# A change to a kernel

A Trainium2 kernel in raw Bass for eight cores. Each change is traced through the code before it is run; then its result is given, and at the end why.

## The inputs

From the reference program:

~~~python
D_MODEL = 1024
BATCH = 8
SEQ = 2048
DEPTH = 1
DEC_BATCH = 128
DEC_SEQ = 4
PAST_LEN = 16384
PAGE_SIZE = 128
N_META = 16
MIX_W = D_MODEL
POOL_W = MIX_W // 2
CONV_W = MIX_W - POOL_W
POOL_WINDOWS = (2, 4, 8, 16)
N_POOL_GROUPS = len(POOL_WINDOWS)
POOL_GC = POOL_W // N_POOL_GROUPS
POOL_BUF = max(POOL_WINDOWS) - 1
CONV_K = 3
D_FF = 2816
EPS = 1e-6
kernel_name = "hybrid_pool_shortconv_convffn_step"
def setup_inputs(seed: int = 0) -> dict:
    key = jax.random.key(seed)
    ks = jax.random.split(key, 20)
    n = jax.random.normal
    f32 = jnp.float32
    return {
        "x_prompt": n(ks[0], (BATCH, SEQ, D_MODEL), f32),
        "x_sample": n(ks[1], (DEC_BATCH, DEC_SEQ, D_MODEL), f32),
        "state_pool": n(ks[2], (DEPTH, DEC_BATCH, POOL_BUF, POOL_W), f32),
        "state_conv": n(ks[3], (DEPTH, DEC_BATCH, CONV_K - 1, CONV_W), f32),
        "state_ffn": n(ks[4], (DEPTH, DEC_BATCH, CONV_K - 1, 2 * D_FF), f32),
        "meta_tokens": n(ks[5], (N_META, D_MODEL), f32),
        "norm_mix": 1.0 + 0.05 * n(ks[6], (DEPTH, D_MODEL), f32),
        "w_in": n(ks[7], (DEPTH, D_MODEL, POOL_W + 3 * CONV_W), f32) * D_MODEL ** -0.5,
        "w_pool": n(ks[8], (DEPTH, N_POOL_GROUPS, POOL_GC, POOL_GC), f32) * POOL_GC ** -0.5,
        "pool_scale": 1.0 + 0.1 * n(ks[9], (DEPTH, POOL_W), f32),
        "conv_w": n(ks[10], (DEPTH, CONV_K, CONV_W), f32) * CONV_K ** -0.5,
        "w_out": n(ks[11], (DEPTH, MIX_W, D_MODEL), f32) * MIX_W ** -0.5,
        "norm_ffn": 1.0 + 0.05 * n(ks[12], (DEPTH, D_MODEL), f32),
        "w_up": n(ks[13], (DEPTH, D_MODEL, 2 * D_FF), f32) * D_MODEL ** -0.5,
        "ffn_conv_w": n(ks[14], (DEPTH, CONV_K, 2 * D_FF), f32) * CONV_K ** -0.5,
        "ffn_conv_b": 0.02 * n(ks[15], (DEPTH, 2 * D_FF), f32),
        "w_down": n(ks[16], (DEPTH, D_FF, D_MODEL), f32) * D_FF ** -0.5,
        "norm_final": 1.0 + 0.05 * n(ks[17], (D_MODEL,), f32),
    }
~~~

## The kernel

This version passes the check below. Parts that the changes do not touch are left out, as marked.

~~~python
from contextlib import ExitStack
import numpy as np
import concourse.bass as bass
import concourse.mybir as mybir
from concourse.bass_utils import run_bass_kernel_spmd
F32 = mybir.dt.float32
BF16 = mybir.dt.bfloat16
AF = mybir.ActivationFunctionType
ALU = mybir.AluOpType
D = 1024
NCORES = 8
SEQ = 2048
NMETA = 16
NSEQ = 16
DSEQ = 4
NPAD = 4
SOFF = NMETA + NPAD
NSM = SOFF + NSEQ * DSEQ
NQ = NSM // 4
DFF = 2816
NFF = 22
EPS = 1e-6
NST = 4
TW = 512
WINDOWS = (2, 4, 8, 16)
NSLOT = 8 + NFF
# ... lines 27 to 29 left out
NW = 4
NX = 5
C_G1, C_G2, C_PS, C_CW, C_FW, C_FB, NCST = 0, 8, 16, 20, 32, 164, 208
ENGS = ("pe", "act", "dve", "pool", "sp")
SAME_ENG_DIST = 1 << 30
class Op:
    __slots__ = ("eng", "fn", "deps", "dsem", "idx", "pos", "sig", "signal")
    def __init__(self, eng, fn, deps, dsem, idx):
        self.eng = eng
        self.fn = fn
        self.deps = deps
        self.dsem = dsem
        self.idx = idx
        self.pos = None
        self.sig = None
        self.signal = False
class Prog:
    def __init__(self):
        self.ops = []
        self.last_writer = {}
        self.readers = {}
    def op(self, eng, fn, reads=(), writes=(), dsem=None):
        deps = set()
        for k in reads:
            w = self.last_writer.get(k)
            if w is not None:
                deps.add(w)
        for k in writes:
            w = self.last_writer.get(k)
            if w is not None:
                deps.add(w)
            deps.update(self.readers.get(k, ()))
        idx = len(self.ops)
        self.ops.append(Op(eng, fn, deps, dsem, idx))
        for k in reads:
            self.readers.setdefault(k, []).append(idx)
        for k in writes:
            self.last_writer[k] = idx
            self.readers[k] = []
        return idx
    def emit(self, nc, final_wait_ops=()):
# ... lines 71 to 75 left out
        for o in ops:
            for d in o.deps:
# ... lines 78 to 80 left out
                elif p.eng != o.eng:
                    p.signal = True
                elif o.eng != "pe" and o.pos - p.pos <= SAME_ENG_DIST:
                    p.signal = True
        for d in final_wait_ops:
# ... lines 86 to 98 left out
        with ExitStack() as es:
            sems = {}
            for k in ["E_" + e for e in ENGS] + dsems:
                sems[k] = es.enter_context(nc.semaphore(k))
            block = es.enter_context(nc.Block())
            def run_stream(ename, eng):
                waited = {}
                for o in streams[ename]:
                    need = {}
                    for d in o.deps:
                        p = ops[d]
                        if p.sig is None:
                            continue
                        if p.dsem is None and p.eng == o.eng and (o.eng == "pe" or o.pos - p.pos > SAME_ENG_DIST):
                            continue
                        s, v = p.sig
# ... lines 115 to 121 left out
                    if o.sig is not None:
                        ins.then_inc(sems[o.sig[0]], 16 if o.dsem is not None else 1)
                if ename == "sp":
                    for d in final_wait_ops:
                        s, v = ops[d].sig
# ... lines 127 to 130 left out
            def _(e):
                run_stream("pe", e)
            @block.scalar
            def _(e):
                run_stream("act", e)
            @block.vector
            def _(e):
                run_stream("dve", e)
            @block.gpsimd
            def _(e):
                run_stream("pool", e)
            @block.sync
            def _(e):
                run_stream("sp", e)
def build_nc():
    nc = bass.Bass("TRN2", target_bir_lowering=False)
    def din(name, shape):
        return nc.dram_tensor(name, shape, F32, kind="ExternalInput").ap()
    def dout(name, shape):
        return nc.dram_tensor(name, shape, F32, kind="ExternalOutput").ap()
# ... lines 151 to 155 left out
    w_pool = din("w_pool", [128, 512])
    cst = din("cst", [128, NCST])
    gfin = din("gfin", [128, D])
    st_pool = din("st_pool", [128, 4 * NSEQ * 15])
# ... lines 160 to 169 left out
    P = Prog()
    finals = []
    with ExitStack() as es:
        def sb(name, shape, dt=F32):
            return es.enter_context(nc.sbuf_tensor(name, shape, dt))
        def psum(name, shape, dt=F32):
            return es.enter_context(nc.psum_tensor(name, shape, dt))
# ... lines 177 to 179 left out
        w_pool_sb = sb("w_pool_sb", [128, 4, 128], BF16)
        cst_sb = sb("cst_sb", [128, NCST])
        gfin_sb = sb("gfin_sb", [128, D])
        ident = sb("ident", [128, 128], BF16)
# ... lines 184 to 188 left out
        hbuf = [sb(f"hbuf{i}", [128, D], BF16) for i in range(3)]
        hT = sb("hT", [128, 8, TW], BF16)
        aT = sb("aT", [128, 8, TW], BF16)
        actT = sb("actT", [128, NFF, TW], BF16)
        sm_arena = sb("sm_arena", [128, 8 * D])
# ... lines 194 to 211 left out
        def sm_keys(lo, hi):
            out = []
            for a, b, ks in sm_parts:
                if a < hi and b > lo:
                    out += [k for k in ks if k not in out]
            return out
# ... lines 218 to 244 left out
        ARENA = 5 * 1028
        arena = sb("arena", [128, ARENA])
        off = 0
        def carve(n):
            nonlocal off
            v = arena[:, off:off + n]
            off += n
            return v
        U = [carve(527) for _ in range(2)]
        AB = [carve(527) for _ in range(2)]
        GC = [carve(512)]
        CV = [carve(514) for _ in range(2)]
        TT = [carve(512) for _ in range(2)]
# ... lines 258 to 263 left out
        G = [psum(f"G{i}", [128, TW]) for i in range(6)]
        TR = [psum(f"TR{i}", [128, 8, 128], BF16) for i in range(2)]
        TRF = [TR[i][:].rearrange("p a b -> p (a b)").bitcast(F32) for i in range(2)]
        NG = len(G)
# ... lines 268 to 272 left out
        def galloc(nref=1):
            assert gfree, "out of PSUM banks (program-order allocation)"
            i = gfree.pop(0)
            gref[i] = nref
            return i
        def gdone(i):
            gref[i] -= 1
            assert gref[i] >= 0
            if gref[i] == 0:
                gfree.append(i)
        def gk(g):
            return ("G", g)
        def gt(g):
            return ("Gt", g)
        def sub(g, k):
            return G[g][:, k * NSM:(k + 1) * NSM]
        S1T = ["arS1_dve", "arS1_pe", "arS1_pool"]
        S3T = ["arS3_act", "arS3_pool"]
        def cc(col):
            return cst_sb[:, col:col + 1]
        wslot += [sm_arena[:, r * D:(r + 1) * D].bitcast(BF16).rearrange("p (a b) -> p a b", b=256) for r in range(1, 8)]
        alias_keys = {NW + r - 1: sm_keys(r * D, (r + 1) * D) for r in range(1, 8)}
        alias_keys_x = sm_keys(0, D)
        x1 = [x1b[:, i, :] for i in range(4)] + [sm_arena[:, 0:D]]
        x1_first = [True]
        def xr_of(s, i):
            return (4 * s + i) % NX
        def load_x1(s, i):
            r = xr_of(s, i)
            r0 = (s * 4 + i) * 128
            extra = []
            if r == NX - 1 and x1_first[0]:
                x1_first[0] = False
                extra = alias_keys_x
            P.op("sp", lambda e: e.dma_start(out=x1[r], in_=xp[r0:r0 + 128, :]),
                 writes=[("x1", r)] + extra, dsem=f"D_x1_{r}")
        load_x1(0, 0)
        P.op("sp", lambda e: e.dma_start(out=cst_sb[:], in_=cst[:, :]), writes=["cst"], dsem="D_cst")
        for i in range(1, 4):
            load_x1(0, i)
        P.op("sp", lambda e: e.dma_start(out=xs_sb[0:NSM, :], in_=xsm[:, :]), writes=["xs"], dsem="D_xs")
        def load_states_s1():
            P.op("sp", lambda e: e.dma_start(out=stc_sb.rearrange("p a b c -> p (a b c)"), in_=st_conv[:, :]),
                 writes=[("stc", j) for j in range(4)], dsem="D_stc")
            P.op("sp", lambda e: e.dma_start(out=stp_sb.rearrange("p a b c -> p (a b c)"), in_=st_pool[:, :]),
                 reads=[("W", 1)], writes=[("stp", j) for j in range(4)], dsem="D_stp")
        def load_states_s3():
            P.op("sp", lambda e: e.dma_start(out=stf_sb.rearrange("p a b c -> p (a b c)"), in_=st_ffn[:, :]),
                 reads=[("aT", 5, 0)], writes=[("stf", c) for c in range(44)], dsem="D_stf")
        def load_gfin():
            P.op("sp", lambda e: e.dma_start(out=gfin_sb[:], in_=gfin[:, :]), writes=["gfin", ("smscr", 1), ("Um", 2), ("UsN", 2), ("UsH", 2)], dsem="D_gfin")
        def mk_consts(e):
            for g, w in enumerate(WINDOWS):
# ... lines 326 to 336 left out
        def mk_ident():
            t = gfin_sb[:, 0:128]
            P.op("pool", lambda e: e.memset(t, 0.0), writes=["gfin"])
            P.op("pool", lambda e: e.affine_select(out=t, in_=t, pattern=[[-1, 128]], compare_op=ALU.not_equal, fill=1.0,
                                                   base=0, channel_multiplier=1), reads=["gfin"], writes=["gfin"])
            P.op("pool", lambda e: e.tensor_copy(out=ident[:], in_=t), reads=["gfin"], writes=["ident"])
        wplan = [t for _ in range(NST) for t in range(NSLOT)]
        resident = []
        def res_dma(dst, src, key, name):
            resident.append((dst, src, key, name))
        for q in range(4):
            res_dma(w_out_sb[:, 2 * q:2 * q + 2, :].rearrange("p a b -> p (a b)"),
# ... lines 349 to 352 left out
        RES_AFTER = {3: (0, 1), 5: (2,), 7: (3,), 11: (4, 5, 6, 7, 8, 9, 10), 16: (11,), 20: (12,), 25: (13,),
                     29: (14,)}
        W_AFTER_X = {0: 0, 1: 2}
# ... lines 356 to 364 left out
        def pump(upto=None):
            while plan:
                kind, i = plan[-1]
                if upto is not None and kind == "w" and i >= upto:
                    return
                if kind == "r":
                    plan.pop()
                    dst, src, key, name = resident[i]
                    P.op("pool", lambda e, dst=dst, src=src: e.dma_start(out=dst, in_=src), writes=key, dsem=name)
                    continue
                if not free_slots:
                    return
                plan.pop()
                slot = free_slots.pop(0)
                slot_of[i] = slot
                extra = []
                if slot >= NW and slot not in alias_done:
                    alias_done.add(slot)
                    extra = alias_keys[slot]
                t = wplan[i]
                P.op("pool", lambda e, slot=slot, t=t: e.dma_start(
                    out=wslot[slot].rearrange("p a b -> p (a b)"), in_=w_str[t, :, :]),
                    reads=[("x1", W_AFTER_X[i])] if i in W_AFTER_X else [], writes=[("W", slot)] + extra, dsem=f"D_w{slot}")
        wuse = [0]
        def next_weights():
            wi = wuse[0]
            wuse[0] += 1
            return slot_of[wi]
        def release(slot):
            free_slots.append(slot)
            pump()
        def norm_stats(src, nrows, junk, junkkey, srckeys, power=False):
            n = nctr[0]
            nctr[0] += 1
            P.op("act", lambda e: e.activation(out=junk, in_=src, func=AF.Square, accum_out=ss_all[0:nrows, n:n + 1]),
                 reads=srckeys, writes=[("ss", n), junkkey])
            if power:
                P.op("pool", lambda e: e.tensor_scalar(out=rs_all[0:nrows, n:n + 1], in0=ss_all[0:nrows, n:n + 1],
                                                       scalar1=1.0 / D, scalar2=EPS, op0=ALU.mult, op1=ALU.add),
                     reads=[("ss", n)], writes=[("rs", n)])
                P.op("pool", lambda e: e.tensor_tensor(out=rs_all[0:nrows, n:n + 1], in0=rs_all[0:nrows, n:n + 1],
                                                       in1=mhalf[0:nrows, :], op=ALU.pow),
                     reads=[("rs", n), "mhalf"], writes=[("rs", n)])
                return n
            P.op("act", lambda e: e.activation(out=rs_all[0:nrows, n:n + 1], in_=ss_all[0:nrows, n:n + 1], func=AF.Sqrt,
                                               scale=1.0 / D, bias=epst[0:nrows, :]),
                 reads=[("ss", n), "epst"], writes=[("rs", n)])
            return n
        def norm_recip(n, nrows):
            P.op("dve", lambda e: e.reciprocal(out=rs_all[0:nrows, n:n + 1], in_=rs_all[0:nrows, n:n + 1]),
                 reads=[("rs", n)], writes=[("rs", n)])
        class Steps:
            def __init__(self, *fns):
                self.fns = list(fns)
            def step(self):
                self.fns.pop(0)()
            def __call__(self):
                while self.fns:
                    self.step()
        def norm_transpose(src, nrows, srckeys, hb, hk, dstT, col0, gcol, dstkeys, power=False):
            hbv = hb[0:nrows, :]
            n = norm_stats(src, nrows, hbv, hk, srckeys, power)
            def scale():
                if power:
                    P.op("dve", lambda e: e.tensor_scalar(out=hbv, in0=src, scalar1=rs_all[0:nrows, n:n + 1],
                                                          scalar2=None, op0=ALU.mult),
                         reads=list(srckeys) + [("rs", n)], writes=[hk])
                    return
                norm_recip(n, nrows)
                P.op("dve", lambda e: e.tensor_scalar(out=hbv, in0=src, scalar1=rs_all[0:nrows, n:n + 1], scalar2=None,
                                                      op0=ALU.mult),
                     reads=list(srckeys) + [("rs", n)], writes=[hk])
            def turn():
                tr = TR[trctr[0] % 2]
                trk = ("TR", trctr[0] % 2)
                trctr[0] += 1
                def do_tr(e):
                    for k in range(8):
                        ins = e.transpose(out=tr[:, k, 0:nrows], in_=hb[0:nrows, k * 128:(k + 1) * 128],
                                          identity=ident[0:nrows, 0:nrows])
                    return ins
                P.op("pe", do_tr, reads=[hk, "ident"], writes=[trk])
                P.op("dve", lambda e: e.tensor_tensor(
                    out=dstT[:, :, col0:col0 + nrows], in0=tr[:, :, 0:nrows],
                    in1=cst_sb[:, gcol:gcol + 8].unsqueeze(2).to_broadcast([128, 8, nrows]), op=ALU.mult),
                    reads=[trk, "cst"], writes=dstkeys)
                if hk in HKI:
                    hfree.append(HKI[hk])
            return Steps(scale, turn)
        def v3(ap, b=4):
            return ap.rearrange("p (a b) -> p a b", b=b)
        hfree = [0, 1, 2]
        HKI = {("hb", i): i for i in range(3)}
        def next_hb(keep=True):
            i = hfree.pop(0)
            if not keep:
                hfree.append(i)
            return hbuf[i], ("hb", i)
        def load_xrot(s, i):
            b = 4 * s + i
            P.op("sp", lambda e: e.dma_start(out=xrot[b % 2][:], in_=xp[b * 128:b * 128 + 128, :]),
                 writes=[("xrot", b % 2)], dsem=f"D_xrot{b % 2}")
        def norm1_block(s, i, power=False):
            if s == 0:
                src, sk = x1[i], ("x1", i)
            else:
                b = 4 * s + i
                src, sk = xrot[b % 2][:], ("xrot", b % 2)
            hb, hk = next_hb()
            return norm_transpose(src, 128, [sk], hb, hk, hT, i * 128, C_G1, [("hT", i)], power)
        def mm_feat(slot, half, rhsT, rhs_keys, ncols, out_ap, g, nk=8, c0=0):
            def f(e):
                for k in range(nk):
                    ins = e.matmul(out_ap, lhsT=wslot[slot][:, k, half * 128:(half + 1) * 128],
                                   rhs=rhsT[:, k, c0:c0 + ncols], start=(k == 0), stop=(k == nk - 1))
                return ins
            P.op("pe", f, reads=[("W", slot)] + rhs_keys, writes=[g] if isinstance(g, tuple) else [gk(g), gt(g)])
        S1_PAIRS = S1_PAIRS_G
        POST_RANK = {("u", False): 0, ("u", True): 0, ("gb", True): 1, ("v", True): 2, ("gc", True): 3, ("gc", False): 1,
                     ("gb", False): 2}
        U_AT = ({3: (1, 1, 4), 2: (2, 2, 5), 1: (4, 4, 8), 0: (7, 7, 8)}, {3: (0,), 2: (1,), 1: (4,), 0: (7,)})
        def stage1(s, mid=None):
            small = (s == 0)
            hkeys = [("hT", i) for i in range(4)]
            slots = {}
            hold = []
            head = {}
            if small:
                for pi in range(2):
                    head[pi] = (next_weights(), [galloc(), galloc()])
                slot, gg = head[0]
                for c0 in (0, 256):
                    for half in range(2):
                        mm_feat(slot, half, hT, [("hT", c0 // 128), ("hT", c0 // 128 + 1)], 256,
                                G[gg[half]][:, c0:c0 + 256], gg[half], c0=c0)
                mid()
                slot, gg = head[1]
                for half in range(2):
                    mm_feat(slot, half, hT, hkeys, TW, G[gg[half]][:, :], gg[half])
            for pi, pair in enumerate(S1_PAIRS):
                if pi in head:
                    slot, gg = head[pi]
                    gsm = galloc(2)
                else:
                    slot = next_weights()
                    gsm = galloc(2) if small else None
                if pi not in head:
                    gg = [galloc(), galloc()]
                    for half in range(2):
                        mm_feat(slot, half, hT, hkeys, TW, G[gg[half]][:, :], gg[half])
                for half, (kind, j) in enumerate(pair):
                    slots[(kind, j)] = (gg[half], gsm, half)
                if small:
                    for half in range(2):
                        mm_feat(slot, half, hTs, ["hTs"], NSM, sub(gsm, half), gsm)
                release(slot)
                for half, (kind, j) in sorted(enumerate(pair), key=lambda t: POST_RANK[t[1][0], "v" in (pair[0][0], pair[1][0])]):
                    g = slots[(kind, j)][0]
                    if kind == "u":
                        main_u_out(j, g)
# ... lines 525 to 539 left out
                    elif kind == "gb":
                        bj = j % 2
                        P.op("dve", lambda e, g=g, j=j, bj=bj: e.tensor_tensor(
                            out=aT[:, 4 + j, :], in0=G[g][:, :], in1=TT[bj], op=ALU.mult),
                            reads=[gk(g), ("TT", bj)], writes=[("aT", 4 + j, i) for i in range(4)] + [gt(g), "arS1_dve"])
                        gdone(g)
                        if small:
                            P.op("dve", lambda e, gsm=gsm, half=half, j=j, bj=bj: e.tensor_tensor(
                                out=v3(aTs[:, 4 + j, :]), in0=v3(sub(gsm, half)), in1=Tcs[bj][:], op=ALU.mult),
                                reads=[gk(gsm), ("Tcs", bj)], writes=[("aTs", 4 + j), gt(gsm)])
                            gdone(gsm)
                if small and pi == 1:
                    scale_wpool()
                if small and pi in (4, 5):
                    fold(2 * pi - 8)
                    fold(2 * pi - 7)
# ... lines 556 to 558 left out
        def small_u(j, gsm, half):
            W = WINDOWS[j]
# ... lines 561 to 571 left out
            def rest():
# ... lines 573 to 582 left out
                    def f(e, cur_m=cur_m, cur_s=cur_s, dst_m=dst_m, dst_s=dst_s, m=m, lo=lo):
                        e.tensor_tensor(out=dst_m[:, lo:31], in0=cur_m[:, lo:31], in1=cur_m[:, lo - m:31 - m], op=ALU.add)
                        return e.tensor_tensor(out=dst_s[:, :, lo:19], in0=cur_s[:, :, lo:19],
                                               in1=cur_s[:, :, lo - m:19 - m], op=ALU.add)
# ... lines 587 to 590 left out
                P.op("pool", lambda e, cur_m=cur_m: e.tensor_tensor(out=cur_m[:, 15:31], in0=cur_m[:, 15:31],
                                                                  in1=invcnt[:, j, :], op=ALU.mult),
                     reads=[("smscr", sc), "invcnt"], writes=[("smscr", sc)])
                def comb(e, cur_m=cur_m, cur_s=cur_s):
                    e.tensor_tensor(out=aTs[:, j, 0:16], in0=cur_m[:, 15:31], in1=um[:, 15:31], op=ALU.subtract)
                    return e.scalar_tensor_tensor(out=v3(aTs[:, j, SOFF:NSM]), in0=cur_s[:, :, 15:19], scalar=1.0 / W,
                                                  in1=us[:, :, 15:19], op0=ALU.mult, op1=ALU.subtract)
                def comb_op():
                    P.op("dve", comb, reads=[("smscr", sc), ("Um", b), ("UsN", b), "invcnt"],
                         writes=[("smscr", sc), ("aTs", j)])
                return comb_op
            return rest
        def main_u_out(j, g):
            b = j % 2
            u = U[b]
            P.op("act", lambda e: e.activation(out=u[:, 15:527], in_=G[g][:, :], func=AF.Copy),
                 reads=[gk(g)] + S3T, writes=[("UN", b), gt(g)])
            gdone(g)
        def main_u(s, j, g):
            W = WINDOWS[j]
# ... lines 611 to 616 left out
            def sums():
# ... lines 618 to 620 left out
                while m < W:
                    lo = 15 - (W - 2 * m)
                    dst = AB[si % 2]
                    P.op("dve", lambda e, cur=cur, dst=dst, m=m, lo=lo: e.tensor_tensor(
                        out=dst[:, lo:527], in0=cur[:, lo:527], in1=cur[:, lo - m:527 - m], op=ALU.add),
                        reads=[("UH", b), ("UN", b), "AB"] + S3T, writes=["AB", "arS1_dve"])
                    cur = dst
                    m *= 2
                    si += 1
                P.op("dve", lambda e, cur=cur: e.scalar_tensor_tensor(
                    out=aT[:, j, :], in0=cur[:, 15:527], scalar=1.0 / W, in1=u[:, 15:527], op0=ALU.mult, op1=ALU.subtract),
                    reads=["AB", ("UN", b)] + S3T, writes=[("aT", j, i) for i in range(4)] + ["arS1_dve"])
            return sums
        def gc_out(g, gsm, half):
            P.op("act", lambda e: e.activation(out=GC[0], in_=G[g][:, :], func=AF.Copy),
                 reads=[gk(g)] + S3T, writes=["GC", gt(g)])
            gdone(g)
            if gsm is not None:
                P.op("act", lambda e: e.activation(out=GCs[:, :], in_=sub(gsm, half), func=AF.Copy),
                     reads=[gk(gsm)], writes=["GCs", gt(gsm)])
                gdone(gsm)
        def small_cv(j, g_v, h_v):
# ... lines 643 to 645 left out
            v_ap = sub(g_v, h_v)
            P.op("dve", lambda e: e.tensor_tensor(out=x[:, :, 2:6], in0=v3(v_ap), in1=v3(GCs[:, :]), op=ALU.mult),
                 reads=[gk(g_v), "GCs"], writes=[("XcvN", b), gt(g_v)])
            gdone(g_v)
            P.op("act", lambda e: e.activation(out=CVsave[:, j, :], in_=x[:, 3, 4:6], func=AF.Copy),
                 reads=[("XcvN", b)], writes=[("CVsave", j)])
            def rest():
                def hist(e):
                    e.tensor_copy(out=x[:, 1:5, 0:2], in_=x[:, 0:4, 4:6])
                    return e.tensor_copy(out=x[:, 5:NQ, 0:2], in_=stc_sb[:, j, :, :])
# ... lines 656 to 658 left out
                P.op("dve", lambda e: e.tensor_scalar(out=t[:], in0=x[:, :, 0:4], scalar1=cc(C_CW + 3 * j), scalar2=None,
                                                      op0=ALU.mult),
                     reads=[("XcvN", b), ("XcvH", b), "cst"], writes=[("Tcs", b)])
                P.op("dve", lambda e: e.scalar_tensor_tensor(out=t[:], in0=x[:, :, 1:5], scalar=cc(C_CW + 3 * j + 1),
                                                              in1=t[:], op0=ALU.mult, op1=ALU.add),
                     reads=[("XcvN", b), ("XcvH", b), ("Tcs", b)], writes=[("Tcs", b)])
                P.op("dve", lambda e: e.scalar_tensor_tensor(out=t[:], in0=x[:, :, 2:6], scalar=cc(C_CW + 3 * j + 2),
                                                              in1=t[:], op0=ALU.mult, op1=ALU.add),
                     reads=[("XcvN", b), ("Tcs", b)], writes=[("Tcs", b)])
            return rest
        def main_cv(s, j, g_v):
# ... lines 670 to 673 left out
            P.op("act", lambda e: e.activation(out=cv[:, 0:2], in_=CVsave[:, j, :], func=AF.Copy),
                 reads=[("CVsave", j)] + S3T, writes=[("CVH", b)])
            P.op("dve", lambda e: e.tensor_tensor(out=cv[:, 2:514], in0=G[g_v][:, :], in1=gcb, op=ALU.mult),
                 reads=[gk(g_v), "GC"] + S3T, writes=[("CVN", b), gt(g_v), "arS1_dve"])
            gdone(g_v)
            P.op("act", lambda e: e.activation(out=CVsave[:, j, :], in_=cv[:, 512:514], func=AF.Copy),
                 reads=[("CVN", b)], writes=[("CVsave", j), "arS1_pool"])
            P.op("dve", lambda e: e.tensor_scalar(out=t, in0=cv[:, 0:512], scalar1=cc(C_CW + 3 * j), scalar2=None,
                                                  op0=ALU.mult),
                 reads=[("CVN", b), ("CVH", b), "cst"] + S3T, writes=[("TT", b)])
            P.op("dve", lambda e: e.scalar_tensor_tensor(out=t, in0=cv[:, 1:513], scalar=cc(C_CW + 3 * j + 1), in1=t,
                                                          op0=ALU.mult, op1=ALU.add),
                 reads=[("CVN", b), ("CVH", b), ("TT", b)], writes=[("TT", b)])
            P.op("dve", lambda e: e.scalar_tensor_tensor(out=t, in0=cv[:, 2:514], scalar=cc(C_CW + 3 * j + 2), in1=t,
                                                          op0=ALU.mult, op1=ALU.add),
                 reads=[("CVN", b), ("TT", b)], writes=[("TT", b), "arS1_dve"])
        def mm_tok(lhsT_of_k, lkey_of_k, nrows, wsb, wkeys, korder, ngrp, ga, gb):
            nk = len(korder)
            per = (nk + ngrp - 1) // ngrp
            for gi in range(0, nk, per):
                ks = korder[gi:gi + per]
                def f(e, ks=ks, gi=gi):
                    for n, k in enumerate(ks):
                        first = (gi + n == 0)
                        lastk = (gi + n == nk - 1)
                        e.matmul(G[ga][0:nrows, :], lhsT=lhsT_of_k(k), rhs=wsb[:, k, 0:512], start=first, stop=lastk)
                        ins = e.matmul(G[gb][0:nrows, :], lhsT=lhsT_of_k(k), rhs=wsb[:, k, 512:1024],
                                       start=first, stop=lastk)
                    return ins
                P.op("pe", f, reads=[lkey_of_k(k) for k in ks] + list(wkeys), writes=[gk(ga), gk(gb), gt(ga), gt(gb)])
        def resid(dst, nrows, dkey, ga, gb):
            def f(e):
                e.tensor_tensor(out=dst[0:nrows, 0:512], in0=G[ga][0:nrows, :], in1=dst[0:nrows, 0:512], op=ALU.add)
                return e.tensor_tensor(out=dst[0:nrows, 512:1024], in0=G[gb][0:nrows, :], in1=dst[0:nrows, 512:1024],
                                       op=ALU.add)
            P.op("dve", f, reads=[gk(ga), gk(gb), dkey], writes=[dkey, gt(ga), gt(gb)])
            gdone(ga)
            gdone(gb)
        S2_KORDER = [4, 5, 3, 2, 6, 1, 7, 0]
        WOUT_KEYS = [("wo", k) for k in range(8)]
        def load_wpool():
            P.op("sp", lambda e: e.dma_start(out=wp_f32, in_=w_pool[:, :]), reads=[("W", 1)], writes=[("actT", 0, i) for i in range(4)]
                 + [("actT", 1, i) for i in range(4)], dsem="D_wpool")
        def scale_wpool():
            for g in range(4):
                P.op("act", lambda e, g=g: e.activation(out=w_pool_sb[:, g, :], in_=wp_f32[:, g * 128:(g + 1) * 128],
                                                        func=AF.Copy, scale=cc(C_PS + g)),
                     reads=[("actT", 0, 0), "cst"], writes=[("wpool", g)])
        def fold(g):
            gab = (galloc(), galloc())
            for h in range(2):
                P.op("pe", lambda e, h=h: e.matmul(G[gab[h]][:, :], lhsT=w_pool_sb[:, g, :],
                                                   rhs=w_out_sb[:, g, h * 512:(h + 1) * 512], start=True, stop=True),
                     reads=[("wpool", g), ("wo", g)], writes=[gk(gab[h]), gt(gab[h])])
            P.op("act", lambda e: e.activation(out=w_out_sb[:, g, 0:512], in_=G[gab[0]][:, :], func=AF.Copy),
                 reads=[gk(gab[0])], writes=[("wo", g), gt(gab[0])])
            P.op("act", lambda e: e.activation(out=w_out_sb[:, g, 512:1024], in_=G[gab[1]][:, :], func=AF.Copy),
                 reads=[gk(gab[1])], writes=[("wo", g), gt(gab[1])])
            gdone(gab[0])
            gdone(gab[1])
        WDOWN_KEYS = [("wdown", q) for q in range(11)]
        def mm_part(lhsT_of_k, lkey_of_k, nrows, wsb, wkeys, ks, first, last, ga, gb):
            def f(e):
                for n, k in enumerate(ks):
                    st, sp = first and n == 0, last and n == len(ks) - 1
                    e.matmul(G[ga][0:nrows, :], lhsT=lhsT_of_k(k), rhs=wsb[:, k, 0:512], start=st, stop=sp)
                    ins = e.matmul(G[gb][0:nrows, :], lhsT=lhsT_of_k(k), rhs=wsb[:, k, 512:1024], start=st, stop=sp)
                return ins
            P.op("pe", f, reads=[lkey_of_k(k) for k in ks] + list(wkeys), writes=[gk(ga), gk(gb), gt(ga), gt(gb)])
        def s2_mm(i, ks, first, last, gab):
            mm_part(lambda k: aT[:, k, i * 128:(i + 1) * 128], lambda k: ("aT", k, i), 128, w_out_sb,
                    [("wo", k) for k in ks],
                    ks, first, last, *gab)
        def s2_post(s, i, gab):
            r = xr_of(s, i)
            resid(x1[r], 128, ("x1", r), *gab)
            hb, hk = next_hb()
            return norm_transpose(x1[r], 128, [("x1", r)], hb, hk, aT, i * 128, C_G2, [("aT", k, i) for k in range(8)])
        def s2_block(s, i):
            gab = (galloc(), galloc())
            s2_mm(i, S2_KORDER, True, True, gab)
            return s2_post(s, i, gab)
        def s2_small_mm(mid):
            ga, gb = galloc(), galloc()
            ks = S2_KORDER[:5]
            mm_part(lambda k: aTs[:, k, 0:NSM], lambda k: ("aTs", k), NSM, w_out_sb, WOUT_KEYS, ks, True, False, ga, gb)
            mid()
            ks = S2_KORDER[5:]
            mm_part(lambda k: aTs[:, k, 0:NSM], lambda k: ("aTs", k), NSM, w_out_sb, WOUT_KEYS, ks, False, True, ga, gb)
            return ga, gb
        def s2_small_post(ga, gb):
            resid(xs_sb, NSM, "xs", ga, gb)
            return norm_transpose(xs_sb[0:NSM, :], NSM, ["xs"], hs, "hs", aTs, 0, C_G2, [("aTs", k) for k in range(8)])
        t1ctr = [0]
        x3ctr = [0]
        def stage3(s, hook=None):
            small = (s == 0)
            last = (s == NST - 1)
            akeys = [("aT", k, i) for k in range(8) for i in range(4)]
            askeys = [("aTs", k) for k in range(8)]
            prev_tail = None
            nslot = next_weights()
            def small_mm(slot):
                i = trctr[0] % 2
                trctr[0] += 1
                for half in range(2):
                    mm_feat(slot, half, aTs, askeys, NSM, TRF[i][:, half * NSM:(half + 1) * NSM], ("TR", i))
                return i
            def post(j, gs, gsm):
                ti = t1ctr[0] % NT1P
                t1ctr[0] += 1
                tp = T1p[ti]
                kh = [("T1h", ti, h) for h in range(2)]
                kb = [("T1b", ti, h) for h in range(2)]
                kt = [("T1t", ti, h) for h in range(2)]
                cs = (j, NFF + j)
                ek = [("Esave", c) for c in cs]
                for h in range(2):
                    c, g = cs[h], gs[h]
                    P.op("act", lambda e, tp=tp, g=g, c=c, h=h: e.activation(
                        out=tp[:, h, 2:514], in_=G[g][:, :], func=AF.Identity, scale=cc(C_FW + 3 * c), bias=cc(C_FB + c)),
                        reads=[gk(g), "cst"] + S1T, writes=[kb[h], kt[h], gt(g)])
                def tail():
                    P.op("act", lambda e: e.activation(out=EsV[:, :, j, :], in_=tp[:, :, 512:514], func=AF.Copy),
                         reads=kt, writes=ek + ["arS3_act"])
                    P.op("act", lambda e: e.activation(out=tp[:, 1, 0:512], in_=tp[:, 1, 0:512], func=AF.Silu),
                         reads=[kh[1], kb[1]], writes=[kh[1], kb[1]])
                    P.op("pool", lambda e: e.tensor_tensor(out=actT[:, j, :], in0=tp[:, 1, 0:512], in1=tp[:, 0, 0:512],
                                                           op=ALU.mult),
                         reads=kh + kb, writes=[("actT", j, i) for i in range(4)] + ["arS3_pool"])
                def rest(gsm=gsm):
# ... lines 805 to 817 left out
                    for h in range(2):
                        c, g = cs[h], gs[h]
                        P.op("dve", lambda e, g=g, c=c, h=h: e.scalar_tensor_tensor(
                            out=tp[:, h, 1:513], in0=G[g][:, :], scalar=cc(C_FW + 3 * c + 1), in1=tp[:, h, 1:513],
                            op0=ALU.mult, op1=ALU.add),
                            reads=[gk(g), kh[h], kb[h], kt[h], "cst"], writes=[kh[h], kb[h], kt[h], gt(g)])
                    for h in range(2):
                        c, g = cs[h], gs[h]
# ... lines 826 to 828 left out
                        P.op("dve", lambda e, g=g, c=c, h=h: e.scalar_tensor_tensor(
                            out=tp[:, h, 0:512], in0=G[g][:, :], scalar=cc(C_FW + 3 * c + 2), in1=tp[:, h, 0:512],
                            op0=ALU.mult, op1=ALU.add),
                            reads=[gk(g), kh[h], kb[h], "cst"], writes=[kh[h], kb[h], gt(g)])
                        gdone(g)
                    prev_tail = tail
# ... lines 835 to 839 left out
            for j in range(NFF):
                slot = nslot
                gs = [galloc(), galloc()]
                if small and j == 0:
                    for half in range(2):
                        mm_feat(slot, half, aT, [("aT", k, i) for k in range(8) for i in range(3)], 384,
                                G[gs[half]][:, 0:384], gs[half])
                    hook(0)
                    for half in range(2):
                        mm_feat(slot, half, aT, [("aT", k, 3) for k in range(8)], 128,
                                G[gs[half]][:, 384:512], gs[half], c0=384)
                    slot0, rest0 = slot, post(0, gs, None)
                    nslot = next_weights()
                    continue
                for half in range(2):
                    mm_feat(slot, half, aT, akeys, TW, G[gs[half]][:, :], gs[half])
                if small and j == 1:
                    rest = post(j, gs, None)
                    hook(1)
# ... lines 859 to 877 left out
        def small_bufs(j):
            xi = j % 2
            return X3p[xi], T3p[xi], ("X3N", xi), ("X3H", xi), ("T3", xi), (j, NFF + j)
        def small_A(j, gsm):
            x, t, kx, kxh, ktt, cs = small_bufs(j)
            P.op("act", lambda e: e.activation(out=x[:, :, :, 2:6],
                                               in_=TRF[gsm][:, 0:2 * NSM].rearrange("p (h q t) -> p h q t", h=2, t=4),
                                               func=AF.Copy),
                 reads=[("TR", gsm)], writes=[kx])
            def hist(e):
                e.tensor_copy(out=x[:, :, 1:5, 0:2], in_=x[:, :, 0:4, 4:6])
                return e.tensor_copy(out=x[:, :, 5:NQ, 0:2], in_=stfV[:, :, j, :, :])
            P.op("pool", hist, reads=[kx, ("stf", cs[0]), ("stf", cs[1]), "zeros"], writes=[kxh])
            P.op("pool", lambda e: e.tensor_copy(out=stfV[:, :, j, :, :], in_=x[:, :, 5:NQ, 4:6]),
                 reads=[kx, kxh], writes=[("stf", cs[0]), ("stf", cs[1])])
        def small_B(j):
            x, t, kx, kxh, ktt, cs = small_bufs(j)
            for h in range(2):
# ... lines 896 to 899 left out
                else:
                    fn = lambda e, c=c: e.tensor_scalar(out=t[:, 0], in0=x[:, 0, :, 0:4], scalar1=cc(C_FW + 3 * c),
                                                        scalar2=cc(C_FB + c), op0=ALU.mult, op1=ALU.add)
                P.op(("pool", "act")[h], fn,
                     reads=[kx, kxh, "cst"], writes=[(ktt, h)])
            for tap in (1, 2):
                for h in range(2):
                    c = cs[h]
                    P.op("dve", lambda e, h=h, c=c, tap=tap: e.scalar_tensor_tensor(
                        out=t[:, h], in0=x[:, h, :, tap:tap + 4], scalar=cc(C_FW + 3 * c + tap), in1=t[:, h],
                        op0=ALU.mult, op1=ALU.add),
                        reads=[kx, kxh, (ktt, h), "cst"], writes=[(ktt, h)])
        def small_C(j):
            x, t, kx, kxh, ktt, cs = small_bufs(j)
            P.op("act", lambda e: e.activation(out=t[:, 1], in_=t[:, 1], func=AF.Silu),
                 reads=[(ktt, 1)], writes=[(ktt, 1)])
            P.op("pool", lambda e: e.tensor_tensor(out=v3(actTs[:, j, :]), in0=t[:, 1], in1=t[:, 0], op=ALU.mult),
                 reads=[(ktt, 0), (ktt, 1)], writes=[("actTs", j)])
        def final_norm_store(dst, nrows, dkey, junk, junkkey, out_ap, src_rows, dsem):
            n = norm_stats(dst[0:nrows, :], nrows, junk, junkkey, [dkey])
            def out():
                norm_recip(n, nrows)
                P.op("dve", lambda e: e.scalar_tensor_tensor(
                    out=dst[0:nrows, :], in0=dst[0:nrows, :], scalar=rs_all[0:nrows, n:n + 1], in1=gfin_sb[0:nrows, :],
                    op0=ALU.mult, op1=ALU.mult), reads=[dkey, ("rs", n), "gfin"], writes=[dkey])
                lo, hi = src_rows
                finals.append(P.op("sp", lambda e: e.dma_start(out=out_ap, in_=dst[lo:hi, :]), reads=[dkey], dsem=dsem))
            return out
        def s4_mm(i, ks, first, last, gab):
            mm_part(lambda k: actT[:, k, i * 128:(i + 1) * 128], lambda k: ("actT", k, i), 128, w_down_sb, WDOWN_KEYS,
                    ks, first, last, *gab)
        def s4_post(s, i, gab):
            r = xr_of(s, i)
            resid(x1[r], 128, ("x1", r), *gab)
            r0 = (s * 4 + i) * 128
            hb, hk = next_hb(False)
            return final_norm_store(x1[r], 128, ("x1", r), hb[:, :], hk, yp[r0:r0 + 128, :], (0, 128), f"D_y_{r}")
        ALLK = list(range(NFF))
        def s4_block(s, i):
            gab = (galloc(), galloc())
            s4_mm(i, ALLK, True, True, gab)
            return lambda: s4_post(s, i, gab)
        def s4_last(s, i):
            r = xr_of(s, i)
            x, xk = x1[r], ("x1", r)
            hb, hk = next_hb(False)
            r0 = (s * 4 + i) * 128
            g = (galloc(), galloc())
            n = nctr[0]
            nctr[0] += 2
            for h in range(2):
                hs_ = slice(h * 512, (h + 1) * 512)
                kk = (xk, h)
                def f(e, h=h, hs_=hs_):
                    for k in ALLK:
                        ins = e.matmul(G[g[h]][:, :], lhsT=actT[:, k, i * 128:(i + 1) * 128], rhs=w_down_sb[:, k, hs_],
                                       start=(k == 0), stop=(k == NFF - 1))
                    return ins
# ... lines 958 to 961 left out
                gdone(g[h])
                P.op("act", lambda e, h=h, hs_=hs_: e.activation(out=hb[:, hs_], in_=x[:, hs_], func=AF.Square,
                                                                 accum_out=ss_all[:, n + h:n + h + 1]),
                     reads=[kk], writes=[("ss", n + h), hk])
                if h == 0:
                    P.op("dve", lambda e: e.tensor_scalar(out=ss_all[:, n:n + 1], in0=ss_all[:, n:n + 1], scalar1=1.0 / D,
                                                          scalar2=EPS, op0=ALU.mult, op1=ALU.add),
                         reads=[("ss", n)], writes=[("ss", n)])
            P.op("act", lambda e: e.activation(out=rs_all[:, n:n + 1], in_=ss_all[:, n + 1:n + 2], func=AF.Sqrt,
                                               scale=1.0 / D, bias=ss_all[:, n:n + 1]),
                 reads=[("ss", n), ("ss", n + 1)], writes=[("rs", n)])
            norm_recip(n, 128)
            for h, eng in ((0, "sp"), (1, "act")):
                hs_ = slice(h * 512, (h + 1) * 512)
                kk = (xk, h)
                P.op("dve", lambda e, hs_=hs_: e.scalar_tensor_tensor(
                    out=x[:, hs_], in0=x[:, hs_], scalar=rs_all[:, n:n + 1], in1=gfin_sb[:, hs_], op0=ALU.mult,
                    op1=ALU.mult), reads=[kk, ("rs", n), "gfin"], writes=[kk])
                finals.append(P.op(eng, lambda e, hs_=hs_: e.dma_start(out=yp[r0:r0 + 128, hs_], in_=x[:, hs_]),
                                   reads=[kk], dsem=f"D_yl{h}"))
        def s4_small():
            ga, gb = galloc(), galloc()
            mm_tok(lambda k: actTs[:, k, 0:NSM], lambda k: ("actTs", k), NSM, w_down_sb, WDOWN_KEYS, ALLK, 1, ga, gb)
            resid(xs_sb, NSM, "xs", ga, gb)
            return final_norm_store(xs_sb, NSM, "xs", hs[0:NSM, :], "hs", ys[:, :], (SOFF, NSM), "D_ys")
        def window(s):
            nx2 = s + 2 if s + 2 < NST else None
            def n1(i):
                return norm1_block(nx2, i) if nx2 is not None else (lambda: None)
# ... lines 991 to 1020 left out
            gab = (galloc(), galloc())
            s4_mm(3, ALLK[0:8], True, False, gab)
            n2[3].step()
            n2[2].step()
            s4_mm(3, ALLK[8:16], False, False, gab)
            n2[3].step()
            s4_mm(3, ALLK[16:NFF], False, True, gab)
            return lambda: s4_post(s, 3, gab)()
        def sample_state_outputs():
            finals.append(P.op("sp", lambda e: e.dma_start(out=o_pool_s[:, :], in_=stp_sb.rearrange("p a b c -> p (a b c)")),
                               reads=[("stp", j) for j in range(4)], dsem="D_o4"))
            finals.append(P.op("sp", lambda e: e.dma_start(out=o_conv_s[:, :], in_=stc_sb.rearrange("p a b c -> p (a b c)")),
                               reads=[("stc", j) for j in range(4)], dsem="D_o5"))
            finals.append(P.op("sp", lambda e: e.dma_start(out=o_ffn_s[:, :], in_=stf_sb.rearrange("p a b c -> p (a b c)")),
                               reads=[("stf", c) for c in range(44)], dsem="D_o6"))
        def prompt_state_outputs():
            finals.append(P.op("sp", lambda e: e.dma_start(out=o_pool_p[:, :], in_=Usave[:].rearrange("p a b -> p (a b)")),
                               reads=[("Usave", j) for j in range(4)], dsem="D_o1"))
            finals.append(P.op("sp", lambda e: e.dma_start(out=o_conv_p[:, :], in_=CVsave[:].rearrange("p a b -> p (a b)")),
                               reads=[("CVsave", j) for j in range(4)], dsem="D_o2"))
            finals.append(P.op("sp", lambda e: e.dma_start(out=o_ffn_p[:, :], in_=OFp[:].rearrange("p a b -> p (a b)")),
                               reads=[("OFp", c) for c in range(44)], dsem="D_o3"))
        P.op("dve", lambda e: e.memset(epst[:], EPS), writes=["epst"])
# ... lines 1044 to 1052 left out
        def keep_busy(n):
            def f(e):
                for _ in range(n):
                    ins = e.matmul(G[5][:, 0:128], lhsT=ident[:], rhs=ident[:], start=True, stop=True)
                return ins
            P.op("pe", f, reads=["ident"], writes=[gk(5), gt(5)])
# ... lines 1059 to 1071 left out
        nb[3].step()
        nbs = norm_transpose(xs_sb[0:NSM, :], NSM, ["xs"], hs, "hs", hTs, 0, C_G1, ["hTs"])
        nbs.step()
        after = stage1(0, nbs)
# ... lines 1076 to 1095 left out
        def n1_start(i):
            n1s[i] = norm1_block(1, i, True)
        def n1_scale(i):
            n1s[i].step()
            if i < 2:
                load_xrot(1, i + 2)
        def n1_turn(i):
            n1s[i].step()
# ... lines 1104 to 1107 left out
        def s3_hook(j):
            if j == 0:
                n2.append(s2_small_post(*gab_s))
                n2[3]()
            elif j == 1:
                n2[4]()
            for fn, i in N1_AT.get(j, ()):
                fn(i)
        for s in range(NST):
# ... lines 1117 to 1125 left out
            if last:
                prompt_state_outputs()
                gabs = [(galloc(), galloc()) for _ in range(2)]
                for i in range(2):
                    s4_mm(i, ALLK[0:NFF - 3], True, False, gabs[i])
                for i in range(2):
                    for k in ALLK[NFF - 3:]:
                        s4_mm(i, [k], False, k == NFF - 1, gabs[i])
                    s4_post(s, i, gabs[i])()
                s4_block(s, 2)()()
# ... lines 1136 to 1143 left out
        P.emit(nc, final_wait_ops=finals)
    return nc
def _col(v, n):
    return np.ascontiguousarray(np.asarray(v, np.float32).reshape(n, 128).T)
_NC_CACHE = {}
def kernel(x_prompt, x_sample, state_pool, state_conv, state_ffn, meta_tokens,
# ... lines 1150 to 1154 left out
    meta_tokens = f(meta_tokens)
    cst = np.zeros((128, NCST), np.float32)
    cst[:, C_G1:C_G1 + 8] = _col(norm_mix[0], 8)
    cst[:, C_G2:C_G2 + 8] = _col(norm_ffn[0], 8)
    cst[:, C_PS:C_PS + 4] = _col(pool_scale[0], 4)
    cw = f(conv_w)[0]
    cst[:, C_CW:C_CW + 12] = cw.reshape(3, 4, 128).transpose(2, 1, 0).reshape(128, 12)
    fw = f(ffn_conv_w)[0]
    cst[:, C_FW:C_FW + 132] = fw.reshape(3, 44, 128).transpose(2, 1, 0).reshape(128, 132)
    cst[:, C_FB:C_FB + 44] = _col(f(ffn_conv_b)[0], 44)
    gfin = np.ascontiguousarray(np.broadcast_to(f(norm_final)[None, :], (128, D)))
    wi0, wu0 = f(w_in)[0].reshape(8, 128, 2048), f(w_up)[0].reshape(8, 128, 2 * DFF)
# ... lines 1167 to 1176 left out
    shared = {
        "w_str": w_str,
        "w_out": np.ascontiguousarray(f(w_out)[0].reshape(8, 128, D).transpose(1, 0, 2)).reshape(128, 8 * D),
        "w_down": np.ascontiguousarray(f(w_down)[0].reshape(NFF, 128, D).transpose(1, 0, 2)).reshape(128, NFF * D),
        "w_pool": np.ascontiguousarray(f(w_pool)[0].transpose(2, 0, 1)).reshape(128, 512), "cst": cst, "gfin": gfin,
    }
    in_maps = []
# ... lines 1184 to 1200 left out
    R = res.results
    y_prompt = np.stack([R[c]["yp"] for c in range(NCORES)], axis=0)
    y_sample = np.concatenate([R[c]["ys"].reshape(NSEQ, DSEQ, D) for c in range(NCORES)], axis=0)
    def unp(name, nch, rows):
        return np.stack([R[c][name].reshape(128, nch, rows).transpose(2, 1, 0).reshape(rows, nch * 128)
                         for c in range(NCORES)], axis=0)[None]
    def uns(name, nch, rows):
        return np.concatenate([R[c][name].reshape(128, nch, NSEQ, rows).transpose(2, 3, 1, 0).reshape(NSEQ, rows, nch * 128)
                               for c in range(NCORES)], axis=0)[None]
# ... lines 1210 to 1214 left out
~~~

## The check

Each version is built for the chip and then run in the instruction-level simulator with its race detector on. The run must end, and the outputs must be finite and agree with the reference within bounds. A version can fail by a data race, a semaphore race, a deadlock, NaN or inf, wrong values, a read of memory that it has not written, or a refusal by the build. The simulator fills memory that was never written with NaN and refuses most reads of bytes that still belong to an earlier tile.

## Change 1, to the kernel above

~~~diff
--- before.py
+++ after.py
@@ -421,7 +421,7 @@
             def __call__(self):
                 while self.fns:
                     self.step()
-        def norm_transpose(src, nrows, srckeys, hb, hk, dstT, col0, gcol, dstkeys, power=False):
+        def norm_transpose(src, nrows, srckeys, hb, hk, dstT, col0, gcol, dstkeys, power=False, dma=False):
             hbv = hb[0:nrows, :]
             n = norm_stats(src, nrows, hbv, hk, srckeys, power)
             def scale():
@@ -434,7 +434,19 @@
                 P.op("dve", lambda e: e.tensor_scalar(out=hbv, in0=src, scalar1=rs_all[0:nrows, n:n + 1], scalar2=None,
                                                       op0=ALU.mult),
                      reads=list(srckeys) + [("rs", n)], writes=[hk])
+            def turn_dma():
+                dst = dstT[:, :, col0:col0 + 128]
+                P.op("sp", lambda e: e.dma_start_transpose(out=dst, in_=hb[:, :]), reads=[hk], writes=dstkeys,
+                     dsem=f"D_turn{HKI[hk]}")
+                P.op("dve", lambda e: e.tensor_tensor(
+                    out=dst, in0=dst, in1=cst_sb[:, gcol:gcol + 8].unsqueeze(2).to_broadcast([128, 8, 128]), op=ALU.mult),
+                    reads=["cst"], writes=dstkeys)
+                if hk in HKI:
+                    hfree.append(HKI[hk])
             def turn():
+                if dma:
+                    turn_dma()
+                    return
                 tr = TR[trctr[0] % 2]
                 trk = ("TR", trctr[0] % 2)
                 trctr[0] += 1
@@ -471,7 +483,7 @@
                 b = 4 * s + i
                 src, sk = xrot[b % 2][:], ("xrot", b % 2)
             hb, hk = next_hb()
-            return norm_transpose(src, 128, [sk], hb, hk, hT, i * 128, C_G1, [("hT", i)], power)
+            return norm_transpose(src, 128, [sk], hb, hk, hT, i * 128, C_G1, [("hT", i)], power, dma=(s >= 1))
         def mm_feat(slot, half, rhsT, rhs_keys, ncols, out_ap, g, nk=8, c0=0):
             def f(e):
                 for k in range(nk):
@@ -748,7 +760,8 @@
             r = xr_of(s, i)
             resid(x1[r], 128, ("x1", r), *gab)
             hb, hk = next_hb()
-            return norm_transpose(x1[r], 128, [("x1", r)], hb, hk, aT, i * 128, C_G2, [("aT", k, i) for k in range(8)])
+            return norm_transpose(x1[r], 128, [("x1", r)], hb, hk, aT, i * 128, C_G2, [("aT", k, i) for k in range(8)],
+                                  dma=(s >= 1 and i < 3))
         def s2_block(s, i):
             gab = (galloc(), galloc())
             s2_mm(i, S2_KORDER, True, True, gab)
~~~

### Trace

1. The diff, hunk by hunk.
 - Hunk 1: `norm_transpose` gains `dma=False`. No buffer is touched.
 - Hunk 2: new `turn_dma`. It adds an SP `dma_start_transpose` from `hb` [128, 1024] bf16 into `dstT[:, :, col0:col0 + 128]` [128, 8, 128] bf16, on semaphore `D_turn{0..2}`. A DVE multiply of that slice in place by `cst_sb[:, gcol:gcol + 8]` follows, then the `hfree` append. `turn` branches to it before it touches `TR` or `trctr`.
 - Hunk 3: `norm1_block` passes `dma=(s >= 1)`, so `hT` for s = 1, 2, 3.
 - Hunk 4: `s2_post` passes `dma=(s >= 1 and i < 3)`, so `aT` columns 0..383 for s = 1, 2, 3. Block 3 stays on PE.

2. Names and defaults. `HKI` is assigned after `norm_transpose`, but `turn_dma` runs only when a step is called, by which time it exists. `D_turn{HKI[hk]}` needs `hk` to be a key of `HKI`. Both DMA callers use `hb, hk = next_hb()`, giving `("hb", i)` with i in 0..2. The `hs` callers keep `dma=False`, so `"hs"` never reaches the lookup. `nrows` is 128 at both DMA callers, which matches the fixed 128 in the new lines. `Steps(scale, turn)` still holds two functions, so the existing `.step()` counts keep their meaning.

3. Is the source complete when the transpose starts? The writer is the DVE `tensor_scalar` with `writes=[hk]`, in the plain path and in the `power` path. The new op has `reads=[hk]`, so `op` adds that DVE op as a dependency. It is on another engine, so `p.signal = True` and SP waits for `E_dve`. For `norm1_block(1, i, True)`, `rs` comes from the pool `pow`, and the scale reads `("rs", n)`. All 128 rows and 1024 columns of `hb` are written by that scale. This closes.

4. Can `hb` be overwritten while the DMA still reads it? `hfree.append` happens at trace time, well before completion. The next user is the Square in `norm_stats`, with `writes=[("ss", n), junkkey]`, where `junkkey` is `hk`. `deps.update(self.readers.get(k, ()))` brings in the DMA, whose signature is its `D_turn` value, and ACT waits for it. Users through `next_hb(False)` in `s4_post` go through the same Square. The `s4_last` Square also writes `hk`. The source is protected.

5. Does the DVE multiply wait for the transposed data? Its `reads=["cst"]` omits `dstkeys`, which looks like a missing read. However, it has `writes=dstkeys`, and the write loop adds `self.last_writer.get(k)`, which is the DMA for every key. For `aT` there are eight keys `("aT", k, i)`, all last written by the same DMA. A dependency with a `dsem` is not skipped by `if p.dsem is None and p.eng == o.eng`, so the wait is on the full value. The Trainium skill says in its DMA page that only the full 16 means all the data landed, and `then_inc(..., 16 ...)` is that amount. The omitted read key costs nothing here.

6. Later consumers. `mm_feat` in stage 1 reads `("hT", i)` and in stage 3 `("aT", k, i)`. The last writer is then the DVE multiply, so PE waits for DVE, not only for the raw transpose. Multiplying before a matmul cannot be bypassed.

7. Is the destination free when the DMA writes? For `hT`, readers of `("hT", i)` are the stage-1 matmuls of the earlier s, which list that key; they join the DMA's dependencies. For `aT`, block i at s = 1: `s2_mm` read `("aT", k, i)` for all eight k, and DVE stage-1 writes carry those keys too. `s2_post` follows `s2_mm`, so the DMA waits for those PE reads. Other blocks use disjoint 128-column ranges: bytes 0, 256, 512 within a 1024-byte row of each k. Block 3's PE-path multiply writes bytes 768..1023, with its own keys. No overlap is left unordered.

8. Semaphore values. Take `D_turn0`: the first use makes it 16, the next 32. Could two uses be in flight together, so that a wait for 16 is met by parts of both? The second DMA waits for a DVE scale, which writes `hk` after the ACT Square, which waits for the first DMA's 16. The chain is DMA 1, Square, scale, DMA 2, for every trip including the last at s = 3. Three names for three buffers keep parallel transposes apart. Each `D_turn` is incremented only by SP transposes. Lines of `emit` that gather `dsems` are left out; the printed `["E_" + e for e in ENGS] + dsems` allocates what they gather.

9. SP ordering. Could SP, now blocked on DVE, hold up a load that DVE needs? Each stream is issued in trace order and every dependency has a smaller index, so the lowest unfinished op is always able to run. For example `n1_scale(i)` issues `load_xrot(1, i + 2)` after its step; that load waits for reads traced earlier. A cycle cannot form, though SP may stall. The wait is longer, not endless.

10. TR rotation. `turn` returns before `trctr[0] += 1`, so parity shifts for later PE transposes and `small_mm`. Can a `TR` buffer now be reused before `small_A` reads it? Overwriting a pending buffer needs two further allocations in trace order; removing allocations cannot add any between a `small_mm` and its `small_A`. Each access uses the actual index in `("TR", i)`. PSUM ordering stays keyed.

11. Operand rules for the transpose. The Trainium skill requires, for the DMA transpose, HWDGE issue, an SBUF destination, 2-byte elements, partitions in multiples of 16 and 32-byte alignment. SP is HWDGE; `hT` and `aT` are bf16 SBUF; 128 partitions; starts are multiples of 256 bytes. Partitions come from dim 0 on both sides. The same page warns that two transposing streams corrupt each other; here every transpose is on SP, so there is one stream, and ordinary DMAs beside it need nothing.

12. The block mapping. The PE path gives `tr[:, k, r]` from `hb[r, k*128+p]`. The DMA's output of [128, 8, 128] from [128, 1024] matches if column c goes to partition c % 128, block c // 128. The Trainium skill does not say how a three-dimensional destination is filled. The shape [P, k, r] fits block-major order naturally; this residual cannot be closed from printed lines.

13. The in-place multiply. Input and output are the same access pattern, bf16, with a broadcast fp32 [128, 8, 1]. Both SBUF inputs start at partition 0, so the different-quadrant hazard does not arise. Rounding equals the old path: the PE transpose also produced bf16 before the same multiply. The values agree if the mapping of step 12 holds.

14. Left-out lines: parts of `window`, `stage1`, `stage3` and the body of `emit` decide when steps run, but the keys order whatever they trace.

15. Weighing. No certain fault was found. The riskiest new access is the DVE multiply without `dstkeys` in `reads`; `writes=dstkeys` closes it through `last_writer`. Buffer reuse is closed by the Square's write of `hk`. What remains is the builder's treatment of a three-dimensional SBUF-to-SBUF transpose. The forecast is a pass, with refusal or wrong layout as the lesser chance.

Verdict before the run: it passes the check (chance of passing: 75 in 100).

### Result

The version passed the check. It also gave the right result on a Trainium2 chip.

## Why change 1 passed

A near version failed with a semaphore race:

~~~text
SemaphoreRace: DVE (I-6159) waits for semaphore $134 D_turn >= 16, which can be met by SP (I-8700) (incremented it to 16) and also by SP (I-8701) (incremented it to 32): on hardware the wait may pass after either.
~~~

From that version to this one:

~~~diff
--- before.py
+++ after.py
@@ -438,5 +438,5 @@
                 dst = dstT[:, :, col0:col0 + 128]
                 P.op("sp", lambda e: e.dma_start_transpose(out=dst, in_=hb[:, :]), reads=[hk], writes=dstkeys,
-                     dsem="D_turn")
+                     dsem=f"D_turn{HKI[hk]}")
                 P.op("dve", lambda e: e.tensor_tensor(
                     out=dst, in0=dst, in1=cst_sb[:, gcol:gcol + 8].unsqueeze(2).to_broadcast([128, 8, 128]), op=ALU.mult),
~~~

The easiest place to break is the completion wait of a transpose. Several transposes can be outstanding on SP together, because blocks of `hT` and `aT` use different `hb` buffers, and where one buffer's scale stands ahead of another buffer's multiply on DVE, and no other wait of SP between the two transposes covers the first, nothing orders the completions of their two transposes. The DVE multiply waits for a count on the transpose's semaphore.

The line that keeps this right is `dsem=f"D_turn{HKI[hk]}"`. One buffer's successive transposes are a chain. The multiply is earlier on DVE than the buffer's next scale, the next Square writes `hk` and so waits for the transpose that read it, the scale follows the Square, and the next transpose reads `hk`. No later increment of that semaphore can come before the earlier wait has passed.

The near version had `dsem="D_turn"`. Its message names a DVE wait for `D_turn >= 16` that SP's I-8700 or I-8701 could meet: two transposes with no order between their completions. They come from different buffers. The DMA skill page gives the rule: two DMAs in flight on one semaphore can satisfy a wait before the first has fully landed, so each in-flight slot needs its own.

The data order is held by `writes=dstkeys`, which makes the multiply depend on the transpose through `last_writer`.

The trace in hindsight. The forecast was right. Step 8 decided it: it asked whether two uses of one `D_turn` could be in flight and closed it with the chain DMA, Square, scale, DMA, and with separate names for the three buffers. Step 15 ranked the multiply's missing read key as riskiest, while the near run shows that the semaphore name was the sharper place; the multiply is sound through `writes=dstkeys`.

Step 12 left the layout of the three-dimensional transpose destination as a guess; the simulator's pass and the correct chip result settle it for this shape. Step 14 leaned on left-out lines only for when steps run.

To carry over. When a change adds DMAs that rotate over several buffers and waits for each one's own count, check that DMAs with no order between them have separate completion semaphores, and that the next DMA on a semaphore is ordered after the wait on the last one or after the last one's completion.
